# A change to a kernel

A Trainium2 kernel in raw Bass. Each change is traced through the code before it is run; then its result is given, and at the end why.

## The inputs

From the reference program:

~~~python
D_MODEL = 1024
BATCH = 1
SEQ = 256
DEPTH = 2
BLOCK = 128
EPS = 1e-6
NEG = -1e30
MLA_HEADS = 8
MLA_Q_RANK = 256
MLA_KV_RANK = 128
MLA_NOPE = 64
MLA_ROPE = 32
MLA_V = 64
MLA_WIDTH = MLA_HEADS * MLA_V
ROPE_THETA = 10000.0
SWA_HEADS = 8
SWA_KV_HEADS = 2
SWA_GROUP = SWA_HEADS // SWA_KV_HEADS
SWA_HEAD_DIM = 64
SWA_WINDOW = 128
SWA_WIDTH = SWA_HEADS * SWA_HEAD_DIM
SWA_KV_WIDTH = SWA_KV_HEADS * SWA_HEAD_DIM
DIFF_HEADS = 4
DIFF_HEAD_DIM = 64
DIFF_WIDTH = DIFF_HEADS * 2 * DIFF_HEAD_DIM
REL_BUCKETS = 32
REL_MAX_DIST = 128
REL_HEADS = SWA_HEADS + DIFF_HEADS
N_BRANCH = 3
IN_SPLITS = (MLA_Q_RANK, MLA_KV_RANK, MLA_ROPE, MLA_WIDTH,
             SWA_WIDTH, SWA_KV_WIDTH, SWA_KV_WIDTH, SWA_WIDTH,
             DIFF_WIDTH, DIFF_WIDTH, DIFF_WIDTH, DIFF_WIDTH,
             N_BRANCH * D_MODEL)
IN_COLS = sum(IN_SPLITS)
N_EVEN = (DEPTH + 1) // 2
N_ODD = DEPTH // 2
LRU_WIDTH = D_MODEL // 2
LRU_BLOCKS = 8
LRU_BLOCK = LRU_WIDTH // LRU_BLOCKS
TOP_K = 2
def setup_inputs(seed=0):
    out = dict(first_inputs(seed))
    for name, value in second_inputs(seed + 1).items():
        if name != "x":
            out[name + "_2"] = value
    return out
def setup_inputs(seed=0):
    import zlib
    import numpy as np
    out = dict(_drawn_inputs(seed))
    spreads = {}
    factors = {'g_q': 4.65,
     'sink': 8.0,
     'norm_mix_2': 2.936,
     'norm_ffn_2': 2.77,
     'norm_final_2': 8.11,
     'ev_ga_b_2': 8.0,
     'ev_gx_b_2': 8.0,
     'ev_f_b_2': 15.131,
     'od_gate_b_2': 5.156,
     'od_head_norm_2': 4.667}
    for name, (base, spread) in spreads.items():
        noise = np.random.default_rng([zlib.crc32(name.encode()), seed]).standard_normal(out[name].shape)
        drawn = base * np.exp(spread * noise) if base else spread * noise
        out[name] = __import__('jax').numpy.asarray(drawn.astype(out[name].dtype))
    for name, factor in factors.items():
        out[name] = (out[name] * factor).astype(out[name].dtype)
    return out
~~~

## The kernel

This version passes the check below. Parts that the changes do not touch are left out, as marked.

~~~python
from contextlib import ExitStack
import numpy as np
import concourse.bass as bass
from concourse import mybir
F32 = mybir.dt.float32
F32R = mybir.dt.float32r
I32 = mybir.dt.int32
U32 = mybir.dt.uint32
ALU = mybir.AluOpType
ACT = mybir.ActivationFunctionType
AX_X = mybir.AxisListType.X
P = 128
# ... lines 13 to 18 left out
def shape_constants(S):
# ... lines 20 to 44 left out
    before = (j < i)
    flip = np.eye(P)[::-1]
    iota = np.tile(np.arange(P)[None, :], (P, 1))
    out = dict(ident=np.eye(P), onehot=onehot, window=window, cos=cos, sin=sin, rot=rot, causal=causal,
               chunkmask=chunkmask, restart=restart, pick=pick, before=before,
               flip=flip, iota=iota)
# ... lines 51 to 53 left out
        self.known, self.counts = known, {}
    def tick(self, sem, *step, by=1):
        self.counts[sem.name] = self.counts.get(sem.name, 0) + by
        self.counts[(sem.name, *step)] = self.counts[sem.name]
        return by
    def when(self, sem, *step):
        return self.known.get((sem.name, *step), 1)
def two_blocks(nc, A, C, out, known):
    _, S, D = A["x"].shape
    L = A["w_in"].shape[0]
    KD, NT = D // P, S // P
    FF = A["ev_ffn_w1_2"].shape[2]
    NE, _, FE = A["od_exp_w1_2"].shape[1:]
    SLOT, RING = 2176, 6
    ticks = Ticks(known)
    tick, when = ticks.tick, ticks.when
# ... lines 70 to 80 left out
    def sem(name):
        return ctx.enter_context(nc.semaphore(name))
# ... lines 83 to 103 left out
    ident = sb("ident", P)
    mean = {n: sb(f"mean{n}", P) for n in (1024, 256, 128)}
    vecs = sb("vecs", 192)
# ... lines 107 to 113 left out
    sbias = sb("sbias", 2 * NT * S, within=dense)
    probsT = sb("probsT", 2, NT, S, within=dense)
    zeros_sb = split(sbias, 2 * NT * S)[:, 0:512]
    sbias = split(sbias, 2, NT, S)
    tmp = sb("tmp", 2, S, within=dense)
# ... lines 119 to 131 left out
    before, iota = mean[256], mean[128]
    flat = place(3 * KD * S)
    gates = split(flat, 24, S)
    table_up, lines = split(flat[:, 0:12 * 384], 12, 384), flat[:, 4608:5120]
    flip, onehot_sb, window_sb = flat[:, 5120:5248], flat[0:32, 5248:5760], None
    table = place(12, 384)
# ... lines 138 to 141 left out
    rowsA, rowsB = cq_flat[:, 0:P], cq_flat[:, P:2 * P]
# ... lines 143 to 145 left out
    qb, kb, vb = place(4, S), place(S), place(NT, P)
    xin = place(8 * S)
    qkc = split(xin, 8, S)
    xin = split(xin, NT, D)
    qc, kc = qkc[:, 0:4], qkc[:, 4:8]
# ... lines 151 to 154 left out
    ada_sum, ada_product = place(2, S), place(KD, S)
# ... lines 156 to 194 left out
    NA = rows[-1][3]
# ... lines 196 to 199 left out
    NB = rows[-1][3] - NA
    def vec(name, i, n=1):
        a = vec_at[name] + i
        return vecs[:, a:a + n]
# ... lines 204 to 208 left out
    c_act, c_t = few(8), few(8)
    modsum, mod, gain, gpost = few(24), few(24), few(8), few(8)
# ... lines 211 to 213 left out
    lamv, lamp, lame = split(few(4 * L), 4, L), few(2 * L), few(2 * L)
    nlam, gsub = few(L), few(L)
    mx, nmx, den, rden, esink, scl = (split(few(8), 4, 2) for _ in range(6))
    fb, eps = few(1), few(1)
# ... lines 218 to 223 left out
    item_expert, item_count = few(MAXI + 1), few(1)
    ssum = few(2)
    loaded_rows, loaded_bias, loaded_tables = sem("loaded_rows"), sem("loaded_bias"), sem("loaded_tables")
    loaded_block2 = sem("loaded_block2")
    loaded_gla, loaded_moe = sem("loaded_gla"), sem("loaded_moe")
    x_in = sem("x_in")
    lines_out, table_in = sem("lines_out"), sem("table_in")
    slot_loaded = [sem(f"slot_loaded{i}") for i in range(RING)]
    consts_set, rows_ready = sem("consts_set"), sem("rows_ready")
    psum_ready = sem("psum_ready")
    act_step, dve_step = sem("act_step"), sem("dve_step")
    x_ready, h_ready, sq_ready, rstd_ready = sem("x_ready"), sem("h_ready"), sem("sq_ready"), sem("rstd_ready")
    left_hi_ready, left_ready = sem("left_hi_ready"), sem("left_ready")
    piece_hi_ready, piece_ready = sem("piece_hi_ready"), sem("piece_ready")
    lame_ready, root_ready = sem("lame_ready"), sem("root_ready")
    vecs_ready, mod_ready, const_ready = sem("vecs_ready"), sem("mod_ready"), sem("const_ready")
    ada_ready, ada1_ready, ada1_step, modsum_ready, table_ready = \
        sem("ada_ready"), sem("ada1_ready"), sem("ada1_step"), sem("modsum_ready"), sem("table_ready")
# ... lines 242 to 258 left out
    stream = []
    where = {}
    loaded_at = []
    def item(key, src, shape=None, copies=None):
        n = len(stream)
        where[key] = n
        shape = shape or tuple(src.shape[1:])
        assert int(np.prod(shape)) <= SLOT
        at = (n % RING) * SLOT
        tile = split(ring[:, at:at + int(np.prod(shape))], *shape)
        copies = copies(tile) if copies else [(tile, src)]
        stream.append((tile, copies))
        loaded_at.append((loaded_at[n - RING] if n >= RING else 0) + 16 * len(copies))
# ... lines 272 to 283 stand in the diff
                 ("kvb", 1440, 1696), ("zb", 1696, 1952), ("zb1", 1952, 2208), ("qc", 2208, 2464),
                 ("qc1", 2464, 2720), ("kc", 2720, 2976), ("kc1", 2976, 3232), ("vc", 3232, 3488),
                 ("vc1", 3488, 3744), ("zc", 3744, 4000), ("zc1", 4000, 4256)]
        for key, a, b in edges:
# ... lines 288 to 300 left out
            if key == "za1":
# ... lines 302 to 304 left out
                    for k in range(2) for a_, b_, c_, d_ in ((0, 512, 0, HEAD), (512, 768, HEAD, HEAD + ROPE))])
                ukv = A["w_ukv"][l].rearrange("p (h d) -> p h d", d=2 * HEAD)
# ... lines 307 to 315 stand in the diff
                    item(("ada", l + 1, j), cols("w_ada", l + 1, 256 * j, 256 * j + 256))
            item(("gcols", l, i), cols("w_in", l, 4256 + 256 * i, 4512 + 256 * i))
# ... lines 318 to 324 left out
    for n, key in enumerate(EVEN_IN):
# ... lines 326 to 336 left out
    for n, key in enumerate(ODD_IN):
# ... lines 338 to 353 left out
        key, j = pieces[n]
# ... lines 355 to 358 left out
    written, freed_at = {}, {}
    def wrote(*key):
        tick(psum_ready, *key)
        return 1
    def psum(eng, *key):
        eng.wait_ge(psum_ready, when(psum_ready, *key))
        return bank[known.get(("bank", *key), 0)]
# ... lines 366 to 372 left out
    SCALE = {"a": float(HEAD + ROPE) ** -0.5, "b": HEAD ** -0.5, "c": HEAD ** -0.5, "f": HEAD ** -0.5}
# ... lines 374 to 391 left out
    def after(q):
# ... lines 393 to 405 left out
    scratch = nc.dram_tensor("scratch", (12, 512), F32, kind="Internal").ap()
    block = ctx.enter_context(nc.Block())
    @block.tensor
    def _(pe):
# ... lines 410 to 412 left out
        def claim(group, key, freed_by, *step):
            n = order[group][turn[group] % 4]
            turn[group] += 1
            if n in busy:
                pe.wait_ge(busy[n][0], busy[n][1])
            busy[n] = (freed_by, when(freed_by, *step))
            ticks.counts[("bank", *key)] = n
            return bank[n]
        def take(*key):
            n = where[key]
            pe.wait_ge(slot_loaded[n % RING], loaded_at[n])
            return stream[n][0]
        def release(*key):
            freed_at[where[key]] = (psum_ready, ticks.counts["psum_ready"])
        def chunk(key, group, freed_by, step, K, left, right, cols=S, rows=P, base=0, fresh=None):
# ... lines 428 to 434 left out
        def mean_square(key, n, scale, tile=sq, first=0):
            b = claim("gemm", ("ms", *key), rstd_ready, *key)
            for k in range(n):
                pe.wait_ge(sq_ready, when(sq_ready, *key, k))
                m = nc.tensor.matmul(b[:, 0:S], mean[scale], tile[:, first + k], start=(k == 0), stop=(k == n - 1))
            m.then_inc(psum_ready, wrote("ms", *key))
        def project(slot, key, n, freed_by, src=h, K=KD, first=0, fresh=None):
# ... lines 442 to 444 left out
        def project_tokens(slot, key, width, freed_by, src=h, K=KD, a=0):
# ... lines 446 to 450 left out
            m.then_inc(psum_ready, wrote(*key))
        def product(b, left, right, first, last):
# ... lines 453 to 461 left out
        def project_piece(item_key, j, key, freed_by, fresh=None):
# ... lines 463 to 468 left out
            m.then_inc(psum_ready, wrote(*key))
            release_piece(item_key, j)
        def project_tokens_pieces(item_key, key, freed_by):
# ... lines 472 to 476 left out
            for t in range(NT):
                for k in range(KD):
                    m = product(b[:, t * 256:t * 256 + 256],
                                [a[:, k, t * P:t * P + P] for a in (left_hi, left_lo)], [a[:, :, k] for a in w],
                                k == 0, k == KD - 1)
            m.then_inc(psum_ready, wrote(*key))
# ... lines 483 to 512 stand in the diff
            .then_inc(psum_ready, wrote("lines"))
        pe.wait_ge(consts_set, when(consts_set, "ones"))
        pe.wait_ge(const_ready, when(const_ready, "lamp"))
        b = claim("gemm", ("lams",), lame_ready, "lame")
        nc.tensor.matmul(b[:, 0:2 * L], ones_sb[0:HEAD, 0:P], lamp[0:HEAD, :], start=True, stop=True)\
            .then_inc(psum_ready, wrote("lams"))
        def scores(u):
# ... lines 520 to 527 left out
            elif br == "c":
                pe.wait_ge(proj_ready, when(proj_ready, "kc", l, i // 2))
            else:
                pe.wait_ge(proj_ready, when(proj_ready, "kf", 3))
                pe.wait_ge(clog_ready, when(clog_ready, "all"))
# ... lines 533 to 551 left out
        def turn_probs(u):
# ... lines 553 to 559 left out
            m.then_inc(psum_ready, wrote("t", br, l, i))
        def values(u):
# ... lines 562 to 579 left out
            m.then_inc(psum_ready, wrote("o", br, l, i))
        def run_units(us, between, ahead=0):
            for u in us[:ahead]:
                scores(u)
            for n in range(len(us) + 2):
# ... lines 585 to 589 left out
                    turn_probs(us[n - 1])
                if n > 1 and us[n - 2][3]:
# ... lines 592 to 598 stand in the diff
                    m = nc.tensor.matmul(b[:, 2 * a + j:2 * a + j + 1], sums[:, a, P * j:P * j + P], ones_sb[:, 0:1],
                                         start=True, stop=True)
# ... lines 601 to 618 stand in the diff
            w = take("ckv", l)
            project(w, ("ckv", l), 1, proj_ready)
            chunk(("kr", l), "gemm", proj_ready, ("kr", l), KD, lambda k: w[:, k, P:2 * P], lambda k: h[:, k])
            release("ckv", l)
            for j in range(2):
                key = "za" + "1" * j
                w = take(key, l)
                project(w, ("za", l), 2, z_ready, first=2 * j)
                release(key, l)
# ... lines 628 to 634 stand in the diff
                chunk(("qn", l, m_), "gemm", proj_ready, ("qn", l, m_), 2,
                      lambda k: w[:, k, P * m_:P * m_ + P], lambda k: cq[:, k])
# ... lines 637 to 648 left out
            for t in range(NT):
                b = claim("gemm", ("va", l, t), proj_ready, "va", l, t)
                nc.tensor.matmul(b, cq[:, 2, P * t:P * t + P], w[:, 1], start=True, stop=True)\
                    .then_inc(psum_ready, wrote("va", l, t))
            release("ukv", l)
            for i in range(2):
                key = "qb" + "1" * i
                w = take(key, l)
                project(w, ("qb", l), 2, proj_ready, first=2 * i)
                release(key, l)
            w = take("kvb", l)
            project(w, ("kb", l), 1, proj_ready)
            project_tokens(w, ("vb", l), P, proj_ready, a=P)
            release("kvb", l)
            for name in ("zb", "qc", "kc", "vc", "zc"):
                for j in range(2):
                    w = take(name + "1" * j, l)
                    if name == "vc":
                        project_tokens(w, ("vc", l, j), 256, proj_ready)
# ... lines 668 to 674 stand in the diff
                    slot[0] = take("gcols", l, n // 2)
                chunk(("gcols", l, n), "gemm", tanh_ready, ("gcols", l, n), KD,
# ... lines 677 to 685 left out
            for i in range(4):
                b = claim("gemm", ("ms", "sub", l, i), rstd_ready, "sub", l, i)
                pe.wait_ge(sq_ready, when(sq_ready, "sub", l, i, 0))
                nc.tensor.matmul(b[:, 0:S], mean[128], subsq[:, i], start=True, stop=True)\
                    .then_inc(psum_ready, wrote("ms", "sub", l, i))
# ... lines 691 to 839 left out
        for name, src, ready in (("h", h, None), ("x", x, None)):
# ... lines 841 to 866 left out
        def scatter():
            for r, n in enumerate(SC):
                t, half = divmod(r, 2)
# ... lines 870 to 881 left out
        m.then_inc(item_products, tick(item_products, by=max(span(item_products), 1)))
# ... lines 883 to 946 left out
    def _(act):
        def fetch(s, dst, src, **how):
            act.dma_start(dst, src, **how).then_inc(s, tick(s, by=16))
        for dst, ap, n, end in rows:
# ... lines 951 to 956 stand in the diff
        for n, name in enumerate(("lam_q1", "lam_k1", "lam_q2", "lam_k2")):
            fetch(loaded_bias, lamv[0:HEAD, n], A[name].rearrange("l d -> d l"),
# ... lines 959 to 962 left out
        fetch(loaded_tables, iota8, C["iota"][:, 0:8])
        fetch(loaded_tables, flip, C["flip"])
# ... lines 965 to 988 stand in the diff
                nc.scalar.activation(sq[:, k], src[:, k], ACT.Square).then_inc(sq_ready, tick(sq_ready, *key, k))
                behind(k)
        def piece_upper(n):
# ... lines 992 to 994 left out
            act.wait_ge(slot_loaded[i % RING], loaded_at[i])
# ... lines 996 to 1000 left out
        def left_upper(key, k, src, *ready):
            act.wait_ge(*ready)
            nc.scalar.activation(left_hi[:, k], src, ACT.Copy).then_inc(left_hi_ready, tick(left_hi_ready, *key, k))
# ... lines 1004 to 1007 left out
        def copy_out(key, dst, n=S):
            b = psum(act, *key)
            nc.scalar.activation(dst, b[0:dst.shape[0], 0:n], ACT.Copy).then_inc(proj_ready, tick(proj_ready, *key))
        def half_tanh(key, dst):
            b = psum(act, *key)
            nc.scalar.activation(dst, b[:, 0:S], ACT.Tanh, scale=0.5).then_inc(tanh_ready, tick(tanh_ready, *key))
        def exps(u):
# ... lines 1015 to 1018 left out
            for t in range(NT):
                s = src[:, S * t:S * t + S] if br == "a" else sbias[:, n % 2, t]
                m = nc.scalar.activation(probs[:, n % 4, t], s, ACT.Exp, bias=nmx[:, n % 4, t:t + 1],
                                         scale=SCALE["a"] if br == "a" else 1.0, accum_out=den[:, n % 4, t:t + 1])
# ... lines 1023 to 1052 left out
        def gate_share(l, n):
            half_tanh(("gcols", l, n), gates[:, n])
            if n in ADA_UNIT and l + 1 < L:
                modulation(l + 1, ADA_UNIT[n])
# ... lines 1057 to 1071 stand in the diff
                nc.scalar.activation(sq[:, c], b[:, 0:S], ACT.Square).then_inc(sq_ready, tick(sq_ready, *name))
                copy_out(key, cq[:, c])
            copy_out(("kr", l), krope)
            for c in range(4):
# ... lines 1076 to 1081 stand in the diff
                copy_out(("qr", l, c), qr[:, c])
            for c in range(4):
                copy_out(("kn", l, c), kn[:, c])
            for t in range(NT):
                copy_out(("va", l, t), va[:, t], n=512)
            for c in range(4):
                copy_out(("qb", l, c), qb[:, c])
            copy_out(("kb", l, 0), kb)
            copy_out(("vb", l), vb.rearrange("p a b -> p (a b)"))
            for c in range(4):
# ... lines 1092 to 1107 stand in the diff
            for c in range(4):
                root("sub", l, c, slot=c)
# ... lines 1110 to 1132 left out
        for i, (name, dst) in enumerate((("xr", conv[:, :, 3:3 + S]), ("yr", yr), ("qf", qf), ("kf", kf))):
# ... lines 1134 to 1136 left out
            if name == "xr":
# ... lines 1138 to 1141 left out
                nc.scalar.activation(lru_p, lru_p, ACT.Exp, scale=-1.0).then_inc(lru_act, tick(lru_act, "lam"))
# ... lines 1143 to 1164 left out
        nc.scalar.activation(ug, ug, ACT.Sqrt, scale=-1.0).then_inc(lru_act, tick(lru_act, "root"))
# ... lines 1166 to 1213 left out
        nc.scalar.activation(kintra, kintra, ACT.Exp, scale=-1.0).then_inc(gla_act, tick(gla_act, "exp"))
        act.wait_ge(gla_dve, when(gla_dve, "one"))
        nc.scalar.activation(kintra, kintra, ACT.Ln).then_inc(gla_act, tick(gla_act, "ln"))
        for hd in range(4):
# ... lines 1218 to 1222 left out
            for n in range(CHUNKS):
                nc.scalar.activation(kstate[:, hd, 64 * n:64 * n + 64], glog[:, hd, 64 * n:64 * n + 64], ACT.Exp,
                                     scale=-1.0, bias=glog[:, hd, 64 * n + 63:64 * n + 64])\
# ... lines 1226 to 1262 left out
        m.then_inc(item_scalar, tick(item_scalar, by=max(span(item_scalar), 1)))
# ... lines 1264 to 1271 left out
        with act.Fori(0, count) as i:
            for q, (w, blk, half) in enumerate(halves):
# ... lines 1274 to 1280 left out
                for step, n in after(q):
                    if step == "hid":
                        act.wait_ge(item_products, at(item_products, i, "half", nth[3, n, 1]))
# ... lines 1284 to 1293 left out
                    elif step == "xe":
                        for g in range(2):
                            act.wait_ge(item_products, at(item_products, i, "gather", g))
                            nc.scalar.activation(xe_hi[:, 4 * g:4 * g + 4].rearrange("p a b -> p (a b)"), bank[GB[g]],
                                                 ACT.Copy).then_inc(item_scalar, tick(item_scalar, "xe", g))
# ... lines 1299 to 1305 left out
        nc.scalar.activation(ssum, ssum, ACT.Sqrt, scale=1.0 / D, bias=eps).then_inc(last_scalar, tick(last_scalar, "root"))
    @block.vector
    def _(dve):
        V = nc.vector
        def link(m):
            m.then_inc(dve_step, tick(dve_step))
            dve.wait_ge(dve_step, ticks.counts["dve_step"])
        def bank_of(*key):
            return bank[known.get(("bank", *key), 0)]
        V.memset(ones_sb, 1.0).then_inc(consts_set, tick(consts_set, "ones"))
# ... lines 1316 to 1326 stand in the diff
        dve.wait_ge(vecs_ready, when(vecs_ready, "all"))
        link(V.scalar_tensor_tensor(c_act, c_t, 1.0, vec("c", 0, 8), ALU.add, ALU.mult))
        V.tensor_scalar(c_act, c_act, 0.5, None, ALU.mult).then_inc(vecs_ready, tick(vecs_ready, "c_act"))
# ... lines 1330 to 1336 stand in the diff
                dve.wait_ge(slot_loaded[n % RING], loaded_at[n])
                ws.append(stream[n][0])
            for k in range(KD):
                for a in range(2):
                    if k == 0:
                        m = V.tensor_scalar(sums[:, a], ws[a][:, k], c_act[:, k:k + 1], None, ALU.mult)
                    else:
                        dve.wait_ge(dve_step, when(dve_step, "ada", l, i, k - 1, a))
                        m = V.scalar_tensor_tensor(sums[:, a], ws[a][:, k], c_act[:, k:k + 1], sums[:, a],
                                                   ALU.mult, ALU.add)
                    if k < KD - 1:
                        m.then_inc(dve_step, tick(dve_step, "ada", l, i, k, a))
                    else:
                        m.then_inc(ada_ready, tick(ada_ready, l, i))
            for a in range(2):
# ... lines 1352 to 1357 stand in the diff
        V.tensor_tensor(lines[0:12, :], b[0:12, :], window_sb, ALU.add)\
            .then_inc(const_ready, tick(const_ready, "lines"))
        for l in range(L):
            for j in range(2):
                V.tensor_tensor(lamp[0:HEAD, 2 * l + j:2 * l + j + 1], lamv[0:HEAD, 2 * j, l:l + 1],
                                lamv[0:HEAD, 2 * j + 1, l:l + 1], ALU.mult)\
                    .then_inc(const_ready, tick(const_ready, "lamp"))
        dve.wait_ge(lame_ready, when(lame_ready, "lame"))
        for l in range(L):
            link(V.tensor_tensor(nlam[:, l:l + 1], lame[:, 2 * l + 1:2 * l + 2], lame[:, 2 * l:2 * l + 1], ALU.subtract))
# ... lines 1368 to 1374 stand in the diff
                .then_inc(rstd_ready, tick(rstd_ready, *key))
            dve.wait_ge(rstd_ready, when(rstd_ready, *key))
            return rstd[:, slot]
# ... lines 1378 to 1434 left out
        def run_units(us):
            for n in range(len(us) + 2):
                if n < len(us):
                    stats(us[n])
                if 0 < n <= len(us):
                    normalise(us[n - 1])
# ... lines 1441 to 1461 stand in the diff
            dve.wait_ge(proj_ready, when(proj_ready, "ckv", l, 0))
            for c in range(2):
# ... lines 1464 to 1468 left out
            def rotate(key, dst, *name):
# ... lines 1470 to 1472 left out
                V.tensor_tensor(dst, dst, tmp[:, 0], ALU.add).then_inc(rope_ready, tick(rope_ready, *name))
                dve.wait_ge(rope_ready, when(rope_ready, *name))
            rotate(("rotk", l), krope, "k", l)
            for c in range(2):
                rotate(("rotq", l, c), qr[:, c], "q", l, c)
            for c in range(4):
# ... lines 1479 to 1484 stand in the diff
                dve.wait_ge(oc_ready, when(oc_ready, "sq", l, c))
                link(V.scalar_tensor_tensor(o["c"][:, c], o["c"][:, c], gsub[:, l:l + 1], r, ALU.mult, ALU.mult))
# ... lines 1487 to 1504 left out
            for c in range(KD):
                V.tensor_tensor(x[:, c], x[:, c], yo[:, c], ALU.add).then_inc(x_ready, tick(x_ready, "l", l, c))
# ... lines 1507 to 1518 left out
        def normed(key, weights, parts=False):
# ... lines 1520 to 1760 left out
        m.then_inc(item_vector, tick(item_vector, by=max(span(item_vector), 1)))
# ... lines 1762 to 1764 left out
        def add(r, sem):
            t, half = divmod(r, 2)
            a = acc[:, t, 512 * half:512 * half + 512]
            V.tensor_tensor(a, bank[(2, 3, 6, 7)[r]], a, ALU.add).then_inc(sem, tick(sem, "add", r))
# ... lines 1769 to 1812 left out
                .then_inc(last_vector, tick(last_vector, "out", t))
# ... lines 1814 to 1844 stand in the diff
        def load(e, q):
            w, blk, half = halves[q]
            dst = ring_slot(q)
            if w == 2:
                src, dst = w2[e, 2 * blk + half], split(dst, 2, D)
# ... lines 1850 to 1857 stand in the diff
                sp.dma_start(tile, src).then_inc(slot_loaded[n % RING], 16)
        sp.wait_ge(psum_ready, when(psum_ready, "ms", "gla", 3))
        for q in range(ERING - 2):
            load(0, q)
        sp.wait_ge(psum_ready, when(psum_ready, "odout", KD - 1))
        for q in range(ERING - 2, ERING):
            load(0, q)
        sp.wait_ge(route_ready, when(route_ready, "items"))
# ... lines 1866 to 1868 left out
        with sp.Fori(0, count - 1) as i:
            e, following = expert(i), expert(i + 1)
            for q in range(NH):
                sp.wait_ge(item_vector, at(item_vector, i, "lo", q))
# ... lines 1873 to 1877 left out
        for q in range(NH - ERING):
            sp.wait_ge(item_vector, at(item_vector, count, "lo", q, items=-1))
            load(e, q + ERING)
        for t in range(NT):
            sp.wait_ge(last_vector, when(last_vector, "out", t))
            sp.dma_start(out[0, P * t:P * t + P, :], acc[:, t]).then_inc(stored, tick(stored, by=16))
        sp.wait_ge(stored, ticks.counts["stored"])
# ... lines 1885 to 1892 left out
def kernel(**inputs):
# ... lines 1894 to 1898 left out
    for _ in range(3):
        nc = bacc.Bacc("TRN2", target_bir_lowering=False, num_devices=1)
        A = {n: nc.dram_tensor(f"in_{n}", a.shape, mybir.dt.from_np(a.dtype), kind="ExternalInput").ap()
             for n, a in arrays.items()}
        C = {n: nc.dram_tensor(f"const_{n}", a.shape, F32, kind="ExternalInput").ap() for n, a in constants.items()}
# ... lines 1904 to 1908 left out
~~~

## The check

Each version is built for the chip and then run in the instruction-level simulator with its race detector on. The run must end, and the outputs must be finite and agree with the reference within bounds. A version can fail by a data race, a semaphore race, a deadlock, NaN or inf, wrong values, a read of memory that it has not written, or a refusal by the build. The simulator fills memory that was never written with NaN and refuses most reads of bytes that still belong to an earlier tile. The race detector takes semaphore waits and drains, with what follows from them, as order. Queue order serves between TensorE's matmuls and transposes, except in the row-tile case below; on another engine it does not order a compute instruction's write after an earlier compute instruction's read, whatever the distance. It also counts as data races, when nothing orders them, two engines on one PSUM bank and 32-partition quadrant, reads included; two matmuls from different row tiles of one tiling mode into one bank and quadrant; and two Pool instructions in which different Q7 cores both read or both write the same 16 partitions, the cores being counted from each operand's start partition. A wait on an engine's compute instruction covers its earlier compute instructions. Most reads of SBUF or PSUM bytes last written under another tensor's name are refused, padding included.

## Change 1, to the kernel above

~~~diff
--- before.py
+++ after.py
@@ -272,12 +272,14 @@
     def cols(name, l, a, b, k=None):
         w = A[name][l]
         return w.rearrange("(k p) n -> p k n", p=P)[:, :, a:b]
-    ADA_ORDER, ADA_VECTOR = (0, 4, 1, 5, 2, 3), 4
-    ADA_AFTER = ("za1", "qb", "zb", "qc")
+    ADA_FIRST = (0, 3, 1, 2)
+    ADA_VECTOR, ADA_POOL = (0, 1, 2), [(0, 3), (0, 4), (0, 5)] + [(l, i) for l in range(1, L) for i in range(6)]
+    ADA_AFTER = [("ckv", 0, 8), ("za1", 0, 9), ("qb", 0, 10), ("kvb", 0, 11), ("zb1", 1, 0), ("qc1", 1, 1),
+                 ("kc1", 1, 2), ("vc1", 1, 3)]
     ADA_UNIT = {1: 1, 7: 2, 13: 3, 19: 4}
     for l in range(L):
         if l == 0:
-            for i in ADA_ORDER:
+            for i in ADA_FIRST:
                 for j in (2 * i, 2 * i + 1):
                     item(("ada", l, j), cols("w_ada", l, 256 * j, 256 * j + 256))
         edges = [("cq", 0, 256), ("ckv", 256, 416), ("za", 416, 672), ("za1", 672, 928), ("qb", 928, 1440),
@@ -307,9 +309,9 @@
                 item(("ukv", l), None, (2, 512), lambda tile: [
                     (tile[:, j].rearrange("p (h d) -> p h d", h=8), ukv[:, :, HEAD * j:HEAD * j + HEAD])
                     for j in range(2)])
-            if key in ADA_AFTER and l + 1 < L:
-                j = ADA_AFTER.index(key)
-                item(("ada", l + 1, j), cols("w_ada", l + 1, 256 * j, 256 * j + 256))
+            for after, ahead, j in ADA_AFTER:
+                if after == key and l + ahead < L and (l == 0 or ahead):
+                    item(("ada", l + ahead, j), cols("w_ada", l + ahead, 256 * j, 256 * j + 256))
         for i in range(12):
             if i % 3 == 0 and l + 1 < L:
                 for j in range(4 + 2 * i // 3, 6 + 2 * i // 3):
@@ -483,30 +485,20 @@
             for j in range(2):
                 release_piece(item_key, j)
         pe.wait_ge(x_in, when(x_in, "ident"))
+        pe.wait_ge(loaded_rows, when(loaded_rows, "all"))
+        b = claim("gemm", ("vecs",), vecs_ready, "all")
+        nc.tensor.transpose(b[:, 0:NA], rowsA[0:NA, :], ident[0:NA, 0:NA])
+        m = nc.tensor.transpose(b[:, NA:NA + NB], rowsB[0:NB, :], ident[0:NB, 0:NB])
+        m.then_inc(psum_ready, wrote("vecs"))
+        pe.wait_ge(x_in, when(x_in, "x"))
         for t in range(NT):
             for g in range(2):
                 b = claim("gemm", ("xT", t, g), x_ready, "in", t, g)
                 for c in range(4):
                     m = nc.tensor.transpose(b[:, P * c:P * c + P], xin[:, t, (4 * g + c) * P:(4 * g + c) * P + P], ident)
                 m.then_inc(psum_ready, wrote("xT", t, g))
-        pe.wait_ge(loaded_rows, when(loaded_rows, "all"))
-        b = claim("gemm", ("vecs",), vecs_ready, "all")
-        nc.tensor.transpose(b[:, 0:NA], rowsA[0:NA, :], ident[0:NA, 0:NA])
-        m = nc.tensor.transpose(b[:, NA:NA + NB], rowsB[0:NB, :], ident[0:NB, 0:NB])
-        m.then_inc(psum_ready, wrote("vecs"))
-        def modulation_direct(l, i):
-            b = claim("gemm", ("mod", l, i), modsum_ready, l, i)
-            for a in range(2):
-                w = take("ada", l, 2 * i + a)
-                for j in range(2):
-                    for k in range(KD):
-                        m = nc.tensor.matmul(b[:, 2 * a + j:2 * a + j + 1], w[:, k, P * j:P * j + P],
-                                             c_act[:, k:k + 1], start=(k == 0), stop=(k == KD - 1))
-            m.then_inc(psum_ready, wrote("mod", l, i))
-            for a in range(2):
-                release("ada", l, 2 * i + a)
-        pe.wait_ge(vecs_ready, when(vecs_ready, "c_act"))
-        modulation_direct(0, 4)
+        pe.wait_ge(consts_set, when(consts_set, "mean"))
+        mean_square(("pre", 0), KD, 1024)
         pe.wait_ge(loaded_bias, when(loaded_bias, "all"))
         b = claim("gemm", ("lines",), const_ready, "lines")
         nc.tensor.matmul(b[0:12, :], rel_bias_sb, onehot_sb, start=True, stop=True)\
@@ -592,7 +584,7 @@
                     values(us[n - 2])
         def modulation(l, i):
             b = claim("gemm", ("mod", l, i), modsum_ready, l, i)
-            ready, sums = (ada1_ready, ada_sum) if l else (ada_ready, tmp if i % 2 == 0 else ada_sum)
+            ready, sums = (ada1_ready, ada_sum) if (l, i) in ADA_POOL else (ada_ready, (tmp, sbias[:, 0], tmp)[i])
             pe.wait_ge(ready, when(ready, l, i))
             for a in range(2):
                 for j in range(2):
@@ -601,18 +593,10 @@
             m.then_inc(psum_ready, wrote("mod", l, i))
         for l in range(L):
             if l == 0:
-                modulation(0, 0)
-                modulation_direct(0, 5)
-                for i in (1, 2, 3):
+                for i in (0, 3, 1, 2):
                     modulation(0, i)
-            mean_square(("pre", l), KD, 1024)
-            if l == 0:
-                pe.wait_ge(table_in, when(table_in, "all"))
-                pe.wait_ge(loaded_tables, when(loaded_tables, "all"))
-                for i in range(12):
-                    b = claim("gemm", ("table", i), table_ready, "table", i)
-                    nc.tensor.matmul(b[:, 0:384], flip, table_up[:, i], start=True, stop=True)\
-                        .then_inc(psum_ready, wrote("table", i))
+            else:
+                mean_square(("pre", l), KD, 1024)
             w = take("cq", l)
             project(w, ("cq", l), 2, proj_ready, fresh=("pre", l))
             release("cq", l)
@@ -628,7 +612,14 @@
             mean_square(("q", l), 2, 256)
             mean_square(("kv", l), 1, 128, first=2)
             pe.wait_ge(proj_ready, when(proj_ready, "kr", l))
+            pe.wait_ge(loaded_tables, when(loaded_tables, "all"))
             chunk(("rotk", l), "gemm", rope_ready, ("k", l), 1, lambda k: rot, lambda k: krope)
+            if l == 0:
+                pe.wait_ge(table_in, when(table_in, "all"))
+                for i in range(12):
+                    b = claim("gemm", ("table", i), table_ready, "table", i)
+                    nc.tensor.matmul(b[:, 0:384], flip, table_up[:, i], start=True, stop=True)\
+                        .then_inc(psum_ready, wrote("table", i))
             w = take("uq", l)
             pe.wait_ge(cn_ready, when(cn_ready, "q", l, 1))
             for m_ in range(4):
@@ -668,7 +659,10 @@
                     else:
                         project(w, (name, l), 2, z_ready if name[0] == "z" else proj_ready, first=2 * j)
                     release(name + "1" * j, l)
-                if name == "qc" and l + 1 < L:
+                if name == "kc" and l == 0:
+                    modulation(0, 4)
+                    modulation(0, 5)
+                if name == "zc" and l + 1 < L:
                     modulation(l + 1, 0)
             def gate_share(n):
                 if n % 2 == 0:
@@ -951,6 +945,9 @@
             base = end - n if dst is rowsA else end - n - NA
             fetch(loaded_rows, dst[base:base + n, :], ap)
         ticks.counts[("loaded_rows", "all")] = ticks.counts["loaded_rows"]
+        act.wait_ge(consts_set, when(consts_set, "eps"))
+        act.wait_ge(vecs_ready, when(vecs_ready, "all"))
+        nc.scalar.activation(c_t, vec("c", 0, 8), ACT.Tanh, scale=0.5).then_inc(act_step, tick(act_step, "c"))
         fetch(loaded_bias, rel_bias_sb, A["rel_bias"])
         fetch(loaded_bias, onehot_sb, C["onehot"])
         fetch(loaded_bias, window_sb, C["window"])
@@ -965,24 +962,12 @@
         for dst, name in ((rot, "rot"), (cos, "cos"), (sin, "sin")):
             fetch(loaded_tables, dst, C[name])
         ticks.counts[("loaded_tables", "all")] = ticks.counts["loaded_tables"]
-        act.wait_ge(consts_set, when(consts_set, "eps"))
-        act.wait_ge(vecs_ready, when(vecs_ready, "all"))
-        nc.scalar.activation(c_t, vec("c", 0, 8), ACT.Tanh, scale=0.5).then_inc(act_step, tick(act_step, "c"))
         def modulation(l, i):
             b = psum(act, "mod", l, i)
             if l > 0:
                 act.wait_ge(mod_ready, when(mod_ready, "mod", l - 1))
             nc.scalar.activation(modsum[:, 4 * i:4 * i + 4], b[:, 0:4], ACT.Copy)\
                 .then_inc(modsum_ready, tick(modsum_ready, l, i))
-        modulation(0, 4)
-        act.wait_ge(const_ready, when(const_ready, "lines"))
-        act.dma_start(scratch, lines[0:12, :]).then_inc(lines_out, tick(lines_out, "all", by=16))
-        b = psum(act, "lams")
-        nc.scalar.activation(lame, b[:, 0:2 * L], ACT.Exp).then_inc(lame_ready, tick(lame_ready, "lame"))
-        act.wait_ge(lines_out, when(lines_out, "all"))
-        shifted = bass.AP(tensor=scratch.tensor, offset=0, ap=[[1, P], [512, 12], [1, 384]])
-        act.dma_start(table_up, shifted).then_inc(table_in, tick(table_in, "all", by=16))
-        act.wait_ge(loaded_tables, when(loaded_tables, "all"))
         def squares(key, n, src, ready, behind=lambda k: None):
             for k in range(n):
                 act.wait_ge(*ready(k))
@@ -1057,15 +1042,19 @@
         for l in range(L):
             squares(("pre", l), KD, x, lambda k: (x_ready, when(x_ready, "in", NT - 1, 1) if l == 0 else
                                                   when(x_ready, "l", l - 1, k)))
-            if l == 0:
-                for i in (0, 5, 1, 2, 3):
-                    modulation(l, i)
             root("pre", l)
             if l == 0:
-                for i in range(12):
-                    b = psum(act, "table", i)
-                    nc.scalar.activation(table[:, i], b[:, 0:384], ACT.Copy)\
-                        .then_inc(table_ready, tick(table_ready, "table", i))
+                modulation(0, 0)
+                act.wait_ge(const_ready, when(const_ready, "lines"))
+                act.dma_start(scratch, lines[0:12, :]).then_inc(lines_out, tick(lines_out, "all", by=16))
+                b = psum(act, "lams")
+                nc.scalar.activation(lame, b[:, 0:2 * L], ACT.Exp).then_inc(lame_ready, tick(lame_ready, "lame"))
+                modulation(0, 3)
+                modulation(0, 1)
+                act.wait_ge(lines_out, when(lines_out, "all"))
+                shifted = bass.AP(tensor=scratch.tensor, offset=0, ap=[[1, P], [512, 12], [1, 384]])
+                act.dma_start(table_up, shifted).then_inc(table_in, tick(table_in, "all", by=16))
+                modulation(0, 2)
             for c, key in enumerate((("cq", l, 0), ("cq", l, 1), ("ckv", l, 0))):
                 b = psum(act, *key)
                 name = ("q", l, c) if c < 2 else ("kv", l, 0)
@@ -1076,6 +1065,11 @@
                 half_tanh(("za", l, c), z["a"][:, c])
             root("q", l, slot=1)
             root("kv", l, slot=2)
+            if l == 0:
+                for i in range(12):
+                    b = psum(act, "table", i)
+                    nc.scalar.activation(table[:, i], b[:, 0:384], ACT.Copy)\
+                        .then_inc(table_ready, tick(table_ready, "table", i))
             for c in range(4):
                 copy_out(("qn", l, c), qn[:, c])
             for c in range(2):
@@ -1092,16 +1086,19 @@
                 half_tanh(("zb", l, c), z["b"][:, c])
             for c in range(4):
                 copy_out(("qc", l, c), qc[:, c])
-            if l + 1 < L:
-                modulation(l + 1, 0)
             for c in range(4):
                 copy_out(("kc", l, c), kc[:, c])
+            if l == 0:
+                modulation(0, 4)
+                modulation(0, 5)
             for j in range(2):
                 b = psum(act, "vc", l, j)
                 nc.scalar.activation(vc[:, :, 256 * j:256 * j + 256], b.rearrange("p (t n) -> p t n", t=NT), ACT.Copy)\
                     .then_inc(proj_ready, tick(proj_ready, "vc", l, j))
             for c in range(4):
                 half_tanh(("zc", l, c), z["c"][:, c])
+            if l + 1 < L:
+                modulation(l + 1, 0)
             run_units(units(l), lambda n: gate_share(l, n))
             if l + 1 < L:
                 modulation(l + 1, 5)
@@ -1316,11 +1313,6 @@
         V.memset(eps, EPS).then_inc(consts_set, tick(consts_set, "eps"))
         for n in mean:
             V.memset(mean[n], 1.0 / n).then_inc(consts_set, tick(consts_set, "mean"))
-        for t in range(NT):
-            for g in range(2):
-                b = psum(dve, "xT", t, g)
-                V.tensor_copy(x[:, 4 * g:4 * g + 4, P * t:P * t + P], b.rearrange("p (c n) -> p c n", n=P))\
-                    .then_inc(x_ready, tick(x_ready, "in", t, g))
         b = psum(dve, "vecs")
         V.tensor_copy(vecs[:, 0:NA + NB], b[:, 0:NA + NB]).then_inc(vecs_ready, tick(vecs_ready, "all"))
         dve.wait_ge(act_step, when(act_step, "c"))
@@ -1330,7 +1322,7 @@
         def modulation(l, i):
             if i > 1:
                 dve.wait_ge(psum_ready, when(psum_ready, "mod", l, i - 2))
-            sums = tmp if i % 2 == 0 else ada_sum
+            sums = (tmp, sbias[:, 0], tmp)[i]
             ws = []
             for a in range(2):
                 n = where["ada", l, 2 * i + a]
@@ -1352,6 +1344,11 @@
                 freed_at[where["ada", l, 2 * i + a]] = (ada_ready, ticks.counts["ada_ready"])
         dve.wait_ge(vecs_ready, when(vecs_ready, "c_act"))
         modulation(0, 0)
+        for t in range(NT):
+            for g in range(2):
+                b = psum(dve, "xT", t, g)
+                V.tensor_copy(x[:, 4 * g:4 * g + 4, P * t:P * t + P], b.rearrange("p (c n) -> p c n", n=P))\
+                    .then_inc(x_ready, tick(x_ready, "in", t, g))
         modulation(0, 1)
         b = psum(dve, "lines")
         dve.wait_ge(loaded_bias, when(loaded_bias, "all"))
@@ -1368,7 +1365,6 @@
             V.tensor_scalar(nlam[:, l:l + 1], nlam[:, l:l + 1], -lam_init(l), None, ALU.add)
             V.tensor_scalar(gsub[:, l:l + 1], vec("g_sub", l), 1.0 - lam_init(l), None, ALU.mult)\
                 .then_inc(dve_step, tick(dve_step, "lam"))
-        dve.wait_ge(loaded_tables, when(loaded_tables, "all"))
         def inverse_root(*key, slot=0):
             dve.wait_ge(root_ready, when(root_ready, *key))
             V.reciprocal(rstd[:, slot], rstd[:, slot])\
@@ -1441,21 +1437,37 @@
                 if n > 1 and us[n - 2][3]:
                     output(us[n - 2])
         for l in range(L):
+            def gate_gain():
+                dve.wait_ge(modsum_ready, when(modsum_ready, l, 5))
+                V.tensor_tensor(mod[:, 16:24], modsum[:, 16:24], vec("b_ada", 24 * l + 16, 8), ALU.add)\
+                    .then_inc(mod_ready, tick(mod_ready, "mod", l))
+                dve.wait_ge(mod_ready, when(mod_ready, "mod", l))
+                V.tensor_tensor(gpost, mod[:, 16:24], vec("g_post", 8 * l, 8), ALU.mult)
+            def shift_gain():
+                dve.wait_ge(modsum_ready, when(modsum_ready, l, 2 if l == 0 else 3))
+                link(V.tensor_tensor(mod[:, 0:16], modsum[:, 0:16], vec("b_ada", 24 * l, 16), ALU.add))
+                link(V.scalar_tensor_tensor(gain, mod[:, 8:16], 1.0, vec("g_pre", 8 * l, 8), ALU.add, ALU.mult))
             if l == 0:
-                for i in range(2, ADA_VECTOR):
-                    modulation(l, i)
-            dve.wait_ge(modsum_ready, when(modsum_ready, l, ADA_ORDER[-1] if l == 0 else 5))
-            V.tensor_tensor(mod, modsum, vec("b_ada", 24 * l, 24), ALU.add).then_inc(mod_ready, tick(mod_ready, "mod", l))
-            dve.wait_ge(mod_ready, when(mod_ready, "mod", l))
-            V.tensor_tensor(gpost, mod[:, 16:24], vec("g_post", 8 * l, 8), ALU.mult)
-            link(V.scalar_tensor_tensor(gain, mod[:, 8:16], 1.0, vec("g_pre", 8 * l, 8), ALU.add, ALU.mult))
-            r = inverse_root("pre", l)
-            for k in range(KD):
-                m = V.scalar_tensor_tensor(h[:, k], x[:, k], gain[:, k:k + 1], r, ALU.mult, ALU.mult)
-            link(m)
-            for k in range(KD):
-                V.tensor_scalar(h[:, k], h[:, k], mod[:, k:k + 1], None, ALU.add)\
-                    .then_inc(h_ready, tick(h_ready, "pre", l, k))
+                r = inverse_root("pre", l)
+                for k in range(KD):
+                    m = V.tensor_tensor(h[:, k], x[:, k], r, ALU.mult)
+                modulation(l, 2)
+                link(m)
+                shift_gain()
+                for k in range(KD):
+                    V.tensor_scalar(h[:, k], h[:, k], gain[:, k:k + 1], mod[:, k:k + 1], ALU.mult, ALU.add)\
+                        .then_inc(h_ready, tick(h_ready, "pre", l, k))
+                dve.wait_ge(loaded_tables, when(loaded_tables, "all"))
+            else:
+                shift_gain()
+                gate_gain()
+                r = inverse_root("pre", l)
+                for k in range(KD):
+                    m = V.scalar_tensor_tensor(h[:, k], x[:, k], gain[:, k:k + 1], r, ALU.mult, ALU.mult)
+                link(m)
+                for k in range(KD):
+                    V.tensor_scalar(h[:, k], h[:, k], mod[:, k:k + 1], None, ALU.add)\
+                        .then_inc(h_ready, tick(h_ready, "pre", l, k))
             for c in range(4):
                 gate("za", z["a"][:, c], l, c)
             r = inverse_root("q", l, slot=1)
@@ -1479,6 +1491,8 @@
                 gate("zb", z["b"][:, c], l, c)
             for c in range(4):
                 gate("zc", z["c"][:, c], l, c)
+            if l == 0:
+                gate_gain()
             run_units(units(l))
             for c in range(4):
                 r = inverse_root("sub", l, c, slot=c)
@@ -1814,31 +1828,28 @@
     @block.gpsimd
     def _(pool_engine):
         pool_engine.wait_ge(vecs_ready, when(vecs_ready, "c_act"))
-        pool_engine.wait_ge(psum_ready, when(psum_ready, "mod", 0, ADA_VECTOR - 1))
         G = nc.gpsimd
-        for l in range(1, L):
-            for i in range(6):
-                if i > 0:
-                    pool_engine.wait_ge(psum_ready, when(psum_ready, "mod", l, i - 1))
-                for a in range(2):
-                    n = where["ada", l, 2 * i + a]
-                    pool_engine.wait_ge(slot_loaded[n % RING], loaded_at[n])
-                    w = stream[n][0]
-                    if "ada1_ready" in ticks.counts:
-                        pool_engine.wait_ge(ada1_ready, ticks.counts["ada1_ready"])
-                    G.tensor_tensor(ada_product, w, c_act.unsqueeze(2).broadcast_to([P, KD, 256]), ALU.mult)\
-                        .then_inc(ada1_step, tick(ada1_step, "product", l, i, a))
-                    freed_at[n] = (ada1_step, ticks.counts["ada1_step"])
-                    for half in (4, 2):
-                        pool_engine.wait_ge(ada1_step, ticks.counts["ada1_step"])
-                        G.tensor_tensor(ada_product[:, 0:half], ada_product[:, 0:half], ada_product[:, half:2 * half],
-                                        ALU.add).then_inc(ada1_step, tick(ada1_step))
+        for n_, (l, i) in enumerate(ADA_POOL):
+            if n_ > 0:
+                pool_engine.wait_ge(psum_ready, when(psum_ready, "mod", *ADA_POOL[n_ - 1]))
+            for a in range(2):
+                n = where["ada", l, 2 * i + a]
+                pool_engine.wait_ge(slot_loaded[n % RING], loaded_at[n])
+                w = stream[n][0]
+                if "ada1_ready" in ticks.counts:
+                    pool_engine.wait_ge(ada1_ready, ticks.counts["ada1_ready"])
+                G.tensor_tensor(ada_product, w, c_act.unsqueeze(2).broadcast_to([P, KD, 256]), ALU.mult)\
+                    .then_inc(ada1_step, tick(ada1_step, "product", l, i, a))
+                freed_at[n] = (ada1_step, ticks.counts["ada1_step"])
+                for half in (4, 2):
                     pool_engine.wait_ge(ada1_step, ticks.counts["ada1_step"])
-                    G.tensor_tensor(ada_sum[:, a], ada_product[:, 0], ada_product[:, 1], ALU.add)\
-                        .then_inc(ada1_ready, tick(ada1_ready, l, i))
+                    G.tensor_tensor(ada_product[:, 0:half], ada_product[:, 0:half], ada_product[:, half:2 * half],
+                                    ALU.add).then_inc(ada1_step, tick(ada1_step))
+                pool_engine.wait_ge(ada1_step, ticks.counts["ada1_step"])
+                G.tensor_tensor(ada_sum[:, a], ada_product[:, 0], ada_product[:, 1], ALU.add)\
+                    .then_inc(ada1_ready, tick(ada1_ready, l, i))
     @block.sync
     def _(sp):
-        sp.dma_start(xin, A["x"][0].rearrange("(t p) d -> p t d", p=P)).then_inc(x_in, tick(x_in, "x", by=16))
         sp.dma_start(ident, C["ident"]).then_inc(x_in, tick(x_in, "ident", by=16))
         w13 = {w: A[f"od_exp_w{w}_2"].rearrange("l e (a k p) f -> (l e) a p k f", a=2, p=P) for w in (1, 3)}
         w2 = A["od_exp_w2_2"].rearrange("l e (a k p) n -> (l e) a p k n", k=2, p=P)
@@ -1850,8 +1861,9 @@
             else:
                 src, dst = w13[w][e, half][:, :, BLK * blk:BLK * blk + BLK], split(dst, 4, BLK)
             sp.dma_start(dst, src).then_inc(expert_loaded[q % ERING], 16)
-        sp.wait_ge(loaded_rows, when(loaded_rows, "all"))
         for n, (_, copies) in enumerate(stream):
+            if n == 4:
+                sp.dma_start(xin, A["x"][0].rearrange("(t p) d -> p t d", p=P)).then_inc(x_in, tick(x_in, "x", by=16))
             if n >= RING:
                 sp.wait_ge(*freed_at[n - RING])
             for tile, src in copies:
~~~

### Trace

1. Hunks in order.
- Stream: `ADA_FIRST` and `ADA_AFTER` change which `("ada", l, j)` weight item sits where in the six-slot ring.
- `ADA_AFTER` loop: items for layer 0 (j 8 to 11) and layer 1 (j 0 to 3) go behind named edges.
- PE start: the vecs transposes move ahead of the x transposes, with a wait on `x_in` "x"; `modulation_direct` goes; `mean_square(("pre", 0))` moves up.
- PE `modulation`: sums come from `tmp`, `sbias[:, 0]`, `tmp`, or from `ada_sum` for Pool pairs.
- PE layer loop: modulations 0, 3, 1, 2; table matmuls move behind `rotk`; (0,4) and (0,5) come after "kc"; (1,0) comes after "zc".
- ACT: the tanh, `lines` DMA, `lame`, table DMA and copies are reordered to match.
- DVE: the x copies follow `modulation(0, 0)`; `gate_gain` and `shift_gain` are split; layer 0 builds `h` in two passes.
- Pool: the loop runs over `ADA_POOL`, nine pairs.
- SP: `ident` goes first, the wait on `loaded_rows` is gone, and x is issued at `n == 4`.

2. Layer 0 stream numbers. `ADA_FIRST` = (0, 3, 1, 2) gives n 0,1 = j 0,1; n 2,3 = j 6,7; n 4,5 = j 2,3; n 6,7 = j 4,5. Then come cq (8), ckv (9), ada 8 (10), za (11) and za1 (12), with the low-rank weights and ada 9 behind za1. The exact layout in the omitted lines there does not matter to later distances.

3. Do the first trips drain? DVE `modulation(0, 0)` frees n 0,1. Pool (0,3) has `n_` = 0, so it waits only for c_act and its loads, then frees n 2,3. DVE `modulation(0, 1)` has `i > 1` false and frees n 4,5. Items 6 and 7 reuse slots 0 and 1, and `modulation(0, 2)` waits for "mod" 0,0, which PE issues before the others. PE takes 0, 3, 1, 2 and ACT copies them in that same order. This stretch moves.

4. Pool pair (0,4): it waits for `when(psum_ready, "mod", 0, 3)`, which PE posts before the cq projection. Its items are ada 8 and ada 9, behind ckv and za1. PE frees cq, ckv, za and so on without needing (0,4), so both items load and are multiplied. `freed_at[n] = (ada1_step, ...)` is met for both.

5. Pool pair (0,5) is `n_` = 2. Before either of its items is read stands `pool_engine.wait_ge(psum_ready, when(psum_ready, "mod", *ADA_POOL[n_ - 1]))`, meaning "mod" 0,4. Its items are ada 10, placed by `("qb", 0, 10)`, and ada 11, placed by `("kvb", 0, 11)`.

6. Where does PE post "mod" 0,4? It is in the loop `for name in ("zb", "qc", "kc", "vc", "zc")`, under `if name == "kc" and l == 0: modulation(0, 4)`. So PE first completes the takes of zb, zb1, qc, qc1, kc and kc1. `psum_ready` is a running count, so the wait needs every earlier PE tick as well.

7. How far behind ada 10 does qc lie in the ring? Call ada 10 number N. The edges then give kvb = N+1, ada 11 = N+2, zb = N+3, zb1 = N+4, ada (1,0) by `("zb1", 1, 0)` = N+5, and qc = N+6. DEPTH is 2, so `l + ahead < L` is 1 < 2 and N+5 exists. With RING = 6, qc uses slot N % 6, the slot of ada 10.

8. SP runs `for n, (_, copies) in enumerate(stream)` and, for n = N+6, `sp.wait_ge(*freed_at[n - RING])`. `freed_at[N]` is set only in the Pool block, to the `ada1_step` count of the (0,5), a = 0 product. That product stands behind the wait of step 5. The chain closes: SP holds qc until Pool multiplies ada 10; Pool holds that until PE posts "mod" 0,4; PE sits in `take("qc", l)` at `pe.wait_ge(slot_loaded[n % RING], loaded_at[n])` for qc.

9. Could omitted lines open the cycle? Extra items between the printed edges would only push qc further back. If the second half of qb were placed after ada 10 it would do the same. ada 11 adds another hold: its slot is wanted by N+8. No other line frees ada 10, because PE's `modulation` takes no ring items and `modulation_direct` is removed. The cycle stands.

10. Was the old order free of this? Old ada j = 2 came behind "zb", and Pool needed "mod" 1,0, posted after qc1. Counting from ada 2 gives zb1 +1, qc +2, ada 3 +3, qc1 +4, all inside six slots. The old layout kept its distance, so the count agrees with a passing version.

11. `x_in`: SP issues `ident` (+16) and, with no wait between them, x (+16) at n = 4. PE's first wait is `when(x_in, "ident")`, now 16; formerly x was ticked first and the value was 32. Can x's increments meet it? Items 0 to 3 carry no wait since n < RING. The Trainium skill's DMA page says completion is not FIFO per issuing engine and that two DMAs in flight on one semaphore can fill each other's count. A wait for 16 can therefore be met by a mix, a second fault of the semaphore-race kind. In the usual timing ident lands well before x.

12. `xin` shares space with `qkc`, but `qc` is written only after the x transposes through `psum_ready` ticks. `table_up` lies in `flat`, the memory of `gates`. `gate_share` writes `gates` in the unit loop, and the table matmuls come earlier on PE with their copies earlier on ACT. `sbias[:, 0]` holds S columns per `a` over `NT` = 2 rows, matching `sums[:, a]`. It overlays `zeros_sb`, whose uses are in omitted lines.

13. DVE `shift_gain` for layer 0 waits for `modsum_ready` l, 2, ACT's last of 0, 3, 1, 2, so columns 0 to 15 are in place. The sum of `h` then uses a two-scalar `tensor_scalar` with [P,1] operands of one dtype, which the skill's VectorE page allows. `gate_gain` waits for modsum 0,5, which never comes once PE is stuck.

14. Weighing: the ring cycle of steps 5 to 8 holds on every schedule, since each edge is program order or a counted wait. The `x_in` ambiguity is earlier in the program but depends on how DMA completions mix. Ranking the certain fault first, the run is expected to stop with PE at qc, SP at qc's slot and Pool before the (0,5) product.

Verdict before the run: it deadlocks (chance of passing: 3 in 100).

### Result

The version failed with a semaphore race.

~~~text
SemaphoreRace: SP (I-11898) increments semaphore 106:x_in from 16 to 32 and is not ordered after PE (I-53)'s wait for it >= 16, which can be met by SP (I-11893) (incremented it to 16) and also by this update: on hardware the wait may pass after either.
~~~

## Trying a fix

Step 11 found it: `ident` takes `x_in` to 16, and the x load at n = 4 takes it to 32 with nothing ordering it after PE's wait for 16. SP must count `ident` before issuing x; one wait there supplies that.

~~~diff
--- before.py
+++ after.py
@@ -660,6 +660,7 @@
                         project(w, (name, l), 2, z_ready if name[0] == "z" else proj_ready, first=2 * j)
                     release(name + "1" * j, l)
+                if name == "zb" and l == 0:
+                    modulation(0, 4)
                 if name == "kc" and l == 0:
-                    modulation(0, 4)
                     modulation(0, 5)
                 if name == "zc" and l + 1 < L:
@@ -1085,4 +1086,6 @@
             for c in range(4):
                 half_tanh(("zb", l, c), z["b"][:, c])
+            if l == 0:
+                modulation(0, 4)
             for c in range(4):
                 copy_out(("qc", l, c), qc[:, c])
@@ -1090,5 +1093,4 @@
                 copy_out(("kc", l, c), kc[:, c])
             if l == 0:
-                modulation(0, 4)
                 modulation(0, 5)
             for j in range(2):
@@ -1452,6 +1454,6 @@
                 for k in range(KD):
                     m = V.tensor_tensor(h[:, k], x[:, k], r, ALU.mult)
+                link(m)
                 modulation(l, 2)
-                link(m)
                 shift_gain()
                 for k in range(KD):
@@ -1864,4 +1866,5 @@
         for n, (_, copies) in enumerate(stream):
             if n == 4:
+                sp.wait_ge(x_in, when(x_in, "ident"))
                 sp.dma_start(xin, A["x"][0].rearrange("(t p) d -> p t d", p=P)).then_inc(x_in, tick(x_in, "x", by=16))
             if n >= RING:
~~~

The x increment now follows the counted `ident` increments. Two hidden faults are mended too: "mod" 0,4 comes before PE takes qc, on PE and ACT alike, opening the ring cycle of steps 5 to 8; and `link(m)` stands before `modulation(l, 2)`, whose `dve_step` waits would otherwise count one increment short, since `m` executes first but is ticked last. Later ring distances recount as free of cycles. Overlays in left-out lines remain the risk. Chance of passing: 77 in 100.

The patched version passed the check.

The patched version, not run on a chip, passes, so no fault that the check sees is left. The last hunk, `sp.wait_ge(x_in, when(x_in, "ident"))`, cures the reported race. It gives up the overlap of the `ident` and x loads and also holds the ring loads from item 4. "SP must count `ident` before issuing x" is too strong: a semaphore for `ident` alone would do as well. The `modulation(0, 4)` and `link(m)` hunks rest on recounts, and no run tested either alone.

## Why change 1 failed

An increment that a wait did not count is safe if it is ordered after the wait or after the increments that the wait counted. Before the change `ident` was ticked last, so its wait asked for both loads.

A chip could be harmed. The Trainium skill's DMA page says that two DMAs in flight on one semaphore can fill each other's count; the vecs transposes could then use an `ident` not fully landed (not run).

The trace in hindsight. Step 11 found the reported fault and quoted the right rule, then set it aside with "In the usual timing ident lands well before x". Step 14 ranked it second because it "depends on how DMA completions mix". That assumed the checker needs the bad mixing to occur. The race detector asks only how the second increment is ordered, so the fault is certain on every schedule, and x is issued at n = 4, long before SP reaches qc.

The ring cycle of steps 5 to 8 stands on recount: ada 10 at N and qc at N+6, with RING 6. The run reported the race and does not show the deadlock. The patched version does not have that cycle: `modulation(0, 4)` now precedes `take("qc", l)`, so Pool can free ada 10 before qc is needed.

The trace passed over `link(m)`. `m` runs before `modulation(l, 2)` but was ticked after it, so a `dve_step` wait inside could be met one increment early. No run showed this either; it rests on the printed lines.

To carry over. When a change reorders the increments of a semaphore shared by two DMAs, or the waits on it, check whether a partial count can be met by the other DMA; unless the later increment is ordered after the wait, or after the increments that the wait counted, it is a semaphore race whatever the usual timing.
